# A change to a kernel

A Trainium2 kernel in raw Bass. Each change is traced through the code before it is run; then its result is given, and at the end why.

## The inputs

From the reference program:

~~~python
D_MODEL = 1024
BATCH = 1
SEQ = 256
DEPTH = 1
EPS = 1e-6
CONV_WIDTH = D_MODEL
CONV_K = 3
GDN_HEADS = 8
GDN_DK = 128
GDN_DV = 128
GDN_CONV_K = 4
GDN_CHUNK = 64
GDN_QK = GDN_HEADS * GDN_DK
GDN_VW = GDN_HEADS * GDN_DV
D_FF = 256 * ((8 * D_MODEL // 3 + 255) // 256)
FFN_CONV_K = 3
IN_SPLITS = (CONV_WIDTH, CONV_WIDTH, CONV_WIDTH, GDN_QK, GDN_QK, GDN_VW, GDN_VW, GDN_HEADS, GDN_HEADS, D_MODEL, D_MODEL)
IN_WIDTH = sum(IN_SPLITS)
N_HEADS_A = 8
HEAD_DIM_A = 64
ROPE_DIM_A = HEAD_DIM_A // 4
NOPE_DIM_A = HEAD_DIM_A - ROPE_DIM_A
KV_RANK = 128
IDX_HEADS = 8
IDX_DIM = 32
IDX_ROPE_DIM = IDX_DIM // 4
TOPK_MAX = 256
N_HEADS_B = 8
HEAD_DIM_B = 64
WIDTH_A = N_HEADS_A * HEAD_DIM_A
WIDTH_B = N_HEADS_B * HEAD_DIM_B
MIX_WIDTH = WIDTH_A + WIDTH_B
Q_BLOCK = 128
ROPE_THETA = 500000.0
PEER_HEADS = 8
N_KEYS = 128
N_EXPERTS = N_KEYS * N_KEYS
PEER_KEY_DIM = 128
PEER_TOPK = 16
PEER_CHUNK = 128
IN_COLS = sum(IN_SIZES)
_drawn_inputs = setup_inputs
def setup_inputs(seed=0):
    out = dict(first_inputs(seed))
    for name, value in second_inputs(seed + 1).items():
        if name != "x":
            out[name + "_2"] = value
    return out
def setup_inputs(seed=0):
    import zlib
    import numpy as np
    out = dict(_drawn_inputs(seed))
    spreads = {}
    factors = {'gdn_norm_g': 5.913,
     'norm_ffn_g': 3.335,
     'g_mix_2': 2.732,
     'g_kv_2': 7.882,
     'g_out_a_2': 8.0,
     'g_out_b_2': 8.0,
     'g_ffn_2': 5.813}
    for name, (base, spread) in spreads.items():
        noise = np.random.default_rng([zlib.crc32(name.encode()), seed]).standard_normal(out[name].shape)
        drawn = base * np.exp(spread * noise) if base else spread * noise
        out[name] = jnp.asarray(drawn.astype(out[name].dtype))
    for name, factor in factors.items():
        out[name] = (out[name] * factor).astype(out[name].dtype)
    return out
~~~

## The kernel

This version passes the check below. Parts that the changes do not touch are left out, as marked.

~~~python
from contextlib import ExitStack
import numpy as np
import concourse.bass as bass
from concourse import mybir
F32 = mybir.dt.float32
U32 = mybir.dt.uint32
I32 = mybir.dt.int32
ALU = mybir.AluOpType
ACT = mybir.ActivationFunctionType
AX = mybir.AxisListType
P = 128
S = 256
NT = S // P
D = 1024
KT = D // P
H = 8
# ... lines 17 to 19 left out
TAKE, PK = 64, 16
# ... lines 21 to 23 left out
FF = 2816
FT = FF // P
BANK = 512
LEVELS = 7
BLK = 16
LEVEL0 = 4
BIG = 1e30
C_ID, C_ONE = 0, P
C_OFF = 2 * P
C_STRICT = C_OFF + (LEVELS - LEVEL0) * P
C_INCL = C_STRICT + P
C_CAUS = C_INCL + P
C_NEG = C_CAUS + NT * S
C_SEL = C_NEG + NT * S
C_IOTA = C_SEL + H * P
C_BLK = C_IOTA + 16
C_EYE = C_BLK + P // BLK
C_HALF = C_EYE + BLK
C_END = C_HALF + 2
def constant_table():
    j = np.arange(P)[:, None]
    i = np.arange(P)[None, :]
    t = np.zeros((P, C_END), np.float32)
    t[:, C_ID:C_ID + P] = i == j
    t[:, C_ONE:C_ONE + P] = 1.0
    for s in range(LEVEL0, LEVELS):
        w = 1 << s
        t[:, C_OFF + (s - LEVEL0) * P:C_OFF + (s - LEVEL0 + 1) * P] = (j // (2 * w) == i // (2 * w)) & (j // w != i // w)
    t[:, C_STRICT:C_STRICT + P] = i > j
    t[:, C_INCL:C_INCL + P] = i >= j
    key = np.arange(S)[None, :]
    for n in range(NT):
        seen = key <= n * P + j
        t[:, C_CAUS + n * S:C_CAUS + (n + 1) * S] = seen
        t[:, C_NEG + n * S:C_NEG + (n + 1) * S] = np.where(seen, 0.0, -BIG)
    for h in range(H):
        t[h, C_SEL + h * P:C_SEL + (h + 1) * P] = 1.0
    t[:, C_IOTA:C_IOTA + 16] = np.arange(16)
    t[:, C_BLK:C_EYE] = j // BLK == np.arange(P // BLK)
    t[:, C_EYE:C_HALF] = j % BLK == np.arange(BLK)
    t[:, C_HALF:C_END] = (j // BLK) % 2 == np.arange(2)
    return t
VEC = {}
_rows = 0
for _name, _n in (("norm_mix_g", 8), ("conv_a_w", 24), ("gdn_conv_w", 96), ("ffn_conv_w", 132), ("norm_ffn_g", 8),
                  ("g_mix_2", 8), ("g_kv_2", 1), ("g_out_a_2", 4), ("g_out_b_2", 4), ("gdn_norm_g", 1), ("c_2", 8)):
    VEC[_name] = (_rows, _n)
    _rows += _n
VROWS = _rows
VT = -(-VROWS // P)
VEC_PIECES = []
for _name, (_row, _n) in VEC.items():
    _done = 0
    while _done < _n:
        _m = min(_n - _done, P - (_row + _done) % P)
        VEC_PIECES.append((_name, _row + _done, _m, _done))
        _done += _m
VEC_DMAS = len(VEC_PIECES) + 4
SETS = NT * P
NS = 3
UPS = FT // 2
INPUTS = """x norm_mix_g w_in conv_a_w gdn_conv_w gdn_A_log gdn_dt_bias gdn_norm_g w_a_out w_b_out w_o norm_ffn_g
w_up ffn_conv_w w_down norm_final_g c_2 positions_2 w_ada_2 b_ada_2 g_mix_2 w_in_2 g_kv_2 w_uk_2 w_uv_2 b_forget_2
g_out_a_2 g_out_b_2 w_out_2 g_ffn_2 w_peer_q_2 peer_keys1_2 peer_keys2_2 peer_u_2 peer_v_2 g_final_2""".split()
SEMAPHORES = """const_in vec_in x_in row_in eps_done vt_ready vt_done rt_done xn_done tr_done hTa hTd pair_ready silu_done
ab_ready ab_dve ab_act gates_done gt_ready gt_done sq_done sum_ready sqrt_done qk_done row_ready row_done qd_done
dexp_done eg_done tok_ready tok_done kk_ready kk_done pick_done blk_done sub_ready sub_used xt_done xx_ready loff_done lq_ready lq_used ld_ready x_done u_ready u_done w_ready
w_done s1_ready s1_done ws_ready vn_done o_ready o_done osq_done osum_ready osqrt_done y_done mix_done wo_ready x1_done
up_silu act_done down_ready x2_done fin_done out_done dve_chain act_chain pool_chain
c_done acc_zero acc_in ada_used small_in ffg_in fin_row_in angle_done sin_done lat_rt lat_done rope_done
score_used fb_dve fb_act cum_done lg_done exp_done pv_ready orow_done oss_done piece_used
wout_ready x3_done best_done soft_done eid_done gelu_done weight_done dot_done vsum_done
wuk_zero diag_done pe_used half_done x_final final_done h2_done""".split()
class Chain:
    def __init__(self, eng, sem):
        self.eng, self.sem, self.n = eng, sem, 0
    def __call__(self, ins):
        ins.then_inc(self.sem, 1)
        self.n += 1
    def wait(self):
# ... lines 104 to 109 stand in the diff
def att_heads(pr):
    return (4 * (pr % 2) + pr // 2, 4 * (pr % 2) + pr // 2 + 2)
def pair_table():
    names = ("h0a h0b tok0 fb0 key qb0a idx0 qb0b sc0a sc0b sc0c sc0d kb0a kb0b lg00 lg01 qa0 lg02 pT00 kn0 va0 lg03 pT01 pT02 qr0 pT03 vb0 "
             "lg04 lg05 pT04 lg06 pT05 lg07 h1a h1b pT06 pT07 mb0 ma0 tok1 g0a g0b pq00 ks00a ks00b fb1 pq01 ks01a ks01b pq02 ks02a ks02b pq03 ks03a ks03b "
             "idx1 qb1a qb1b sc1a sc1b kb1a kb1b sc1c sc1d qa1 kn1 va1 vb1 | "
             "lg10 lg11 qr1 pT10 lg12 pT11 lg13 pT12 lg14 pT13 lg15 pT14 lg16 pT15 lg17 pT16 pT17 mb1 ma1 g1a g1b "
             "pq10 ks10a ks10b pq11 ks11a ks11b pq12 ks12a ks12b pq13 ks13a ks13b").split()
    turns = [len(range(b, PAIR0, 4)) for b in range(4)]
    table, wide, at = {}, 4, PAIR0
    for name in names:
        if name == "|":
            wide = 2
            continue
        b = at % 4 if wide == 4 else len(table) % 2
        table[name] = (at, b, turns[b])
        turns[b] += 1
        at += 1
    return table
PAIR = pair_table()
ON_DVE = tuple(range(232, 254, 2))
ON_PE = [n for n in range(SETS) if n not in ON_DVE]
PE_AT = {n: i for i, n in enumerate(ON_PE)}
MOD0 = 44 + 2 * (UPS - 1)
def up_pair(m, g):
    return 44 + 2 * m + g + (9 if m == UPS - 1 else 0)
ADA_AT = {1: [0], 2: [1, 2], 3: [3], 4: [4, 5], 5: [6], 6: [7, 8], 7: [9], 8: [10, 11]}
def lag(n):
    return PK + min(max((n - 40) // 8, 0), 8)
def behind(n):
    return min(max(n - lag(n), 0), SETS)
def gather_order():
    order, v = [], 0
    for n in range(SETS):
        while v < behind(n):
            order.append(("v", v))
            v += 1
        order.append(("u", n))
    return order + [("v", n) for n in range(v, SETS)]
ORDER = gather_order()
PLACE = {who: g for g, who in enumerate(ORDER)}
JOIN = {SLOTS: 1, 192: 10}
def slot_table():
    free, table, held, known = list(range(SLOTS)), [], {}, SLOTS
    for g in range(2 * SETS):
        for _ in range(JOIN.get(g, 0)):
            free.insert(known - SLOTS if g == SLOTS else known - SLOTS - 1, known)
            known += 1
        i = free.pop(0)
        free.append(i)
        turn, before = held.get(i, (0, None))
        table.append((i, turn, before))
        held[i] = (turn + 1, g)
    return table
GATHER = slot_table()
def weight_blocks(A):
    w_in = A["w_in"][0].rearrange("(k p) n -> p k n", p=P)
    at = {"bg": 0, "cg": 1024, "xv": 2048, "q": 3072, "k": 4096, "v": 5120, "z": 6144, "ga": 7184, "gb": 8208}
    out = []
    count = {}
    def add(name, src, k, n, signal, by):
        count[signal] = count.get(signal, 0) + by
        out.append((name, src, k, n, signal, count[signal]))
    def inp(name, half):
        c = at[name] + half * BANK
        add(name, w_in[:, :, c:c + BANK], KT, BANK, "pair_ready", 2)
    for name in ("q", "k", "v"):
        inp(name, 0), inp(name, 1)
    add("ab", w_in[:, :, 7168:7184], KT, 16, "ab_ready", 1)
    inp("z", 0), inp("z", 1)
    for half in range(2):
        for name in ("cg", "xv", "bg"):
            inp(name, half)
    for name in ("ga", "gb"):
        inp(name, 0), inp(name, 1)
    for name, w in (("wa", "w_a_out"), ("wb", "w_b_out"), ("wo", "w_o")):
        for half in range(2):
            src = A[w][0].rearrange("(k p) n -> p k n", p=P)[:, :, half * BANK:(half + 1) * BANK]
            add(name, src, KT, BANK, *(("wo_ready", 3 if half == 0 else 1) if name == "wo" else ("pair_ready", 2)))
    up = A["w_up"][0].rearrange("(k p) (g n) -> p k g n", p=P, g=2)
# ... lines 190 to 225 left out
def program(nc, A, out):
    ctx = ExitStack()
    with ctx:
# ... lines 229 to 240 left out
        stat = sb("stat", [P, 48])
# ... lines 242 to 246 left out
        arena = sb("arena", [P, 110 * 256])
# ... lines 248 to 265 left out
        DT, LT, X, XT, Vb = (heads16(62 + 8 * i) for i in range(5))
# ... lines 267 to 328 left out
        gsoft = region(103, NT * P).rearrange("p (t c) -> p t c", t=NT)
# ... lines 330 to 365 left out
        def _(sp):
            sp.dma_start(x[:, :, :], A["x"][0].rearrange("(t p) d -> p t d", p=P)).then_inc(s["x_in"], 16)
            sp.dma_start(cst[:, :], A["consts"][:, :]).then_inc(s["const_in"], 16)
            for name, row, m, r0 in VEC_PIECES:
# ... lines 370 to 375 left out
                t, r = divmod(row, P)
# ... lines 377 to 384 left out
            for i, (name, src, k, cols, _, _) in enumerate(blocks):
# ... lines 386 to 428 left out
        def _(pe):
# ... lines 430 to 569 left out
            for lv in range(LEVELS - LEVEL0):
                for g in range(4):
# ... lines 572 to 575 left out
                    for e in range(4 * g, 4 * g + 4):
                        mm = nc.tensor.matmul(bank[4 + g][:, (e % 4) * P:(e % 4 + 1) * P], Loff[:, e, :], X[:, e, :],
# ... lines 578 to 693 left out
            def by_token(t, name, cols):
                o = claim_bank(f"{name}{t}")
                if t == 0:
                    weights(at[name])
                    for k in range(KT):
                        mm = nc.tensor.matmul(o[:, 0:2 * cols], hT[:, k, tiles_of[t]], slot(at[name])[:, k, :],
                                              start=k == 0, stop=k == KT - 1)
                else:
                    for half in range(2):
                        w = landed_piece(PIECE[name] + half)
                        for k in range(KT):
                            mm = nc.tensor.matmul(o[:, half * cols:(half + 1) * cols], hT[:, k, tiles_of[t]], w[:, k, :],
# ... lines 706 to 827 left out
            def until(tick):
                while summed[0] < behind(tick - 3):
# ... lines 830 to 833 left out
                    t, c = divmod(n, P)
# ... lines 835 to 969 left out
        def _(act):
            chain = Chain(act, s["act_chain"])
            A_ = nc.scalar.activation
            def norm_stats(n, ready, count):
                act.wait_ge(s[ready], count)
                for t in range(NT):
                    if t:
                        chain.wait()
                    chain(A_(spare if ready == 'x_final' else xn[:, t, :], x[:, t, :], ACT.Square, accum_out=stat[:, t:t + 1]))
                chain.wait()
                A_(stat[:, 4:6], stat[:, 0:2], ACT.Sqrt, scale=1.0 / D, bias=eps[:, 0:1]).then_inc(s["rt_done"], 1)
            def tile_stats(t, ready, each=2):
                act.wait_ge(s[ready], each * (t + 1))
                chain(A_(spare if ready == 'x_final' else xn[:, t, :], x[:, t, :], ACT.Square, accum_out=stat[:, t:t + 1]))
                chain.wait()
                A_(stat[:, 4 + t:5 + t], stat[:, t:t + 1], ACT.Sqrt, scale=1.0 / D, bias=eps[:, 0:1]).then_inc(s["rt_done"], 1)
# ... lines 986 to 1041 left out
            for p in range(28, 36):
                evac(p, sga if p < 32 else sgb, 2 * ((p - 28) % 4), ACT.Sigmoid)
                if p == 29:
                    for g in range(4):
                        act.wait_ge(s["xx_ready"], g + 1)
                        A_(X[:, 4 * g:4 * g + 4, :], bank[4 + g][:, :], ACT.Copy).then_inc(s["x_done"], 1)
# ... lines 1048 to 1060 left out
            for n in range(4):
                t, g = divmod(n, 2)
# ... lines 1063 to 1096 left out
            def copy_bank(name, dst, cols, scale=1.0, func=ACT.Copy, first=0, free=True):
                act.wait_ge(s["pair_ready"], filled(name))
                src = bank_of(name)[:, first:first + cols]
                if len(dst.shape) == 3:
                    src = src.rearrange("p (a c) -> p a c", a=dst.shape[1])
                elif len(dst.shape) == 4:
# ... lines 1103 to 1110 left out
            def latent_stats(t):
                emptied(act, f"tok{t}")
                chain(A_(rls[0][:, 0, 0, :], tokp[:, 0:P], ACT.Square, accum_out=stat[:, 8 + t:9 + t]))
                chain.wait()
                A_(stat[:, 10 + t:11 + t], stat[:, 8 + t:9 + t], ACT.Sqrt, scale=1.0 / P, bias=eps[:, 0:1]).then_inc(s["lat_rt"], 1)
# ... lines 1116 to 1143 left out
            def branch_stats(t, br):
                c = 2 * t + 1 - br
                act.wait_ge(s["orow_done"], c + 1)
                chain(A_(rls[0].rearrange("p r u s -> p (r u s)")[:, 0:BANK], xn[:, t, br * BANK:(br + 1) * BANK], ACT.Square,
                         accum_out=stat[:, 16 + c:17 + c]))
                chain.wait()
                A_(stat[:, 20 + c:21 + c], stat[:, 16 + c:17 + c], ACT.Sqrt, scale=1.0 / BANK, bias=eps[:, 0:1]).then_inc(s["oss_done"], 1)
# ... lines 1151 to 1158 left out
            def soften(head):
                t, h = divmod(head, H)
                mine = gsoft[:, t, h * PK:(h + 1) * PK]
                act.wait_ge(s["best_done"], head + 1)
                A_(mine, mine, ACT.Exp).then_inc(s["soft_done"], 1)
            def activate(head):
                t, h = divmod(head, H)
                cols = slice(h * PK, (h + 1) * PK)
                act.wait_ge(s["dot_done"], (head + 1) * PK)
                A_(wgt[:, t, cols], dots[:, t, cols], ACT.Gelu).then_inc(s["gelu_done"], 1)
            laid, ticks = [0], [0]
            def until(tick):
                while ticks[0] < tick:
                    m = ticks[0]
                    ticks[0] += 1
                    head = m // PK - 1
                    if m % PK == 1 and 0 <= head < 2 * H:
                        activate(head)
                        if head + 1 < 2 * H:
                            soften(head + 1)
                    while laid[0] < behind(m - 2):
                        n = laid[0]
                        laid[0] += 1
                        t, c = divmod(n, P)
# ... lines 1183 to 1186 left out
                        act.wait_ge(s["weight_done"], n // PK + 1)
# ... lines 1188 to 1293 left out
            A_(stat[:, 5:6], amax[:, 2:3], ACT.Sqrt, scale=1.0 / D, bias=amax[:, 3:4]).then_inc(s["rt_done"], 1)
        @block.vector
        def _(dve):
            chain = Chain(dve, s["dve_chain"])
            V = nc.vector
            def norm_rows(n):
                dve.wait_ge(s["rt_done"], n + 1)
                chain(V.reciprocal(stat[:, 6:8], stat[:, 4:6]))
                chain.wait()
                for t in range(NT):
                    V.tensor_scalar(xn[:, t, :], x[:, t, :], stat[:, 6 + t:7 + t], None, ALU.mult).then_inc(s["xn_done"], 1)
# ... lines 1305 to 1382 left out
            chain(V.reciprocal(small[:, 7, :], small[:, 7, :]))
# ... lines 1384 to 1393 left out
            for n, buf in ((0, qT), (1, kT)):
                flat = buf.rearrange("p f s -> p (f s)")
                for b in range(4):
                    dve.wait_ge(s["sqrt_done"], 4 * n + b + 1)
                    c = slice(b * BANK, (b + 1) * BANK)
                    chain(V.reciprocal(rn[:, c], rn[:, c]))
# ... lines 1400 to 1490 left out
            for n in range(8):
# ... lines 1492 to 1497 left out
                elif t == 0:
# ... lines 1499 to 1508 left out
            for lv in range(LEVELS - LEVEL0):
                for g in range(4):
# ... lines 1511 to 1514 left out
                    if lv < LEVELS - LEVEL0 - 1:
                        chain(V.tensor_tensor(X[:, c, :], X[:, c, :], src, ALU.subtract))
# ... lines 1517 to 1525 left out
            for b in range(4):
                dve.wait_ge(s["osqrt_done"], b + 1)
                c = slice(b * BANK, (b + 1) * BANK)
                chain(V.reciprocal(rn[:, c], rn[:, c]))
# ... lines 1530 to 1542 left out
            def inverse_root(t, n):
                dve.wait_ge(s["rt_done"], n)
                chain(V.reciprocal(stat[:, 6 + t:7 + t], stat[:, 4 + t:5 + t]))
# ... lines 1546 to 1554 left out
            for t in range(NT):
                inverse_root(t, 2 + t)
                V.tensor_scalar(xn[:, t, :], x[:, t, :], stat[:, 6 + t:7 + t], None, ALU.mult).then_inc(s["xn_done"], 1)
# ... lines 1558 to 1586 left out
            def finish_block(t):
# ... lines 1588 to 1592 left out
                V.scalar_tensor_tensor(out=x[:, t, :], in0=x[:, t, :], scalar=stat[:, 6 + t:7 + t], in1=nfg,
# ... lines 1594 to 1596 left out
                V.tensor_scalar(xn[:, t, :], x[:, t, :], stat[:, 6 + t:7 + t], None, ALU.mult).then_inc(s["xn_done"], 1)
# ... lines 1598 to 1617 left out
            def rotate_tok(t):
# ... lines 1619 to 1627 left out
                chain(V.reciprocal(stat[:, 12 + t:13 + t], stat[:, 10 + t:11 + t]))
                chain.wait()
                V.tensor_scalar(latn, tokp[:, 0:P], stat[:, 12 + t:13 + t], None, ALU.mult).then_inc(s["lat_done"], 1)
# ... lines 1631 to 1669 left out
                n = (t + 1) * P
                chain(V.tensor_tensor(work[:, 0:n], score[:, 0:n], neg[t], ALU.add))
                chain.wait()
            def take_round(t):
                part = work[:, 0:(t + 1) * P]
                chain(V.max(top8[:, :], part))
                chain.wait()
                chain(V.match_replace(part, top8[:, :], part, FAR))
                chain.wait()
            def mask_taken(t):
                n = (t + 1) * P
                chain(V.tensor_scalar(negA[:, 0:n], work[:, 0:n], -2e38, BIG, ALU.is_le, ALU.mult))
                chain.wait()
                chain(V.scalar_tensor_tensor(out=negA[:, 0:n], in0=negA[:, 0:n], scalar=-BIG, in1=neg[t], op0=ALU.add, op1=ALU.add))
                chain.wait()
            def mask_logits(t, unit):
                ring, n, name = (4, 2)[t], (t + 1) * P, f"lg{t}{unit}"
                dve.wait_ge(s["pair_ready"], filled(name))
                if unit >= ring:
                    dve.wait_ge(s["pair_ready"], filled(f"pT{t}{unit - ring}"))
                for f in range(2):
                    m = 2 * (UNITS * t + unit) + f
                    ins = V.tensor_tensor_reduce(lgs[t][:, unit % ring, f, :], bank_of(name)[:, f * n:(f + 1) * n],
                                                 neg[t] if unit < 4 else negA[:, 0:n], -1.0, -FAR, ALU.add, ALU.min, amax[:, m:m + 1])
                    if f:
                        ins.then_inc(empties(name), 1)
            def branch_rows(t, br):
                c = 2 * t + 1 - br
                dve.wait_ge(s["pv_ready"], 4 * (c + 1))
                dve.wait_ge(s["exp_done"], 8 * (c + 1))
                b = 2 * br + t
                chain(V.reciprocal(ssum[:, 32 + b * H:32 + (b + 1) * H], ssum[:, b * H:(b + 1) * H]))
                chain.wait()
                V.tensor_tensor(xn[:, t, br * BANK:(br + 1) * BANK].rearrange("p (h n) -> p h n", h=H),
                                bank[(4, 2)[t] + br][:, :].rearrange("p (h n) -> p h n", h=H),
                                ssum[:, 32 + b * H:32 + (b + 1) * H].unsqueeze(2).to_broadcast([P, H, 64]),
                                ALU.mult).then_inc(s["orow_done"], 1)
            def branch_norm(t, br):
                c = 2 * t + 1 - br
                dve.wait_ge(s["oss_done"], c + 1)
                dve.wait_ge(s["orow_done"], c + 1)
                chain(V.reciprocal(stat[:, 24 + c:25 + c], stat[:, 20 + c:21 + c]))
                chain.wait()
                part = xn[:, t, br * BANK:(br + 1) * BANK]
                V.tensor_scalar(part, part, stat[:, 24 + c:25 + c], None, ALU.mult).then_inc(s["xn_done"], 1)
            def gain_evac(t):
                name, c = f"ma{t}", VEC["g_out_a_2"][0]
                dve.wait_ge(s["pair_ready"], filled(name))
                V.tensor_tensor(hT[:, 0:4, t * P:(t + 1) * P], bank_of(name)[:, :].rearrange("p (k c) -> p k c", k=4),
                                vec[:, c:c + 4].unsqueeze(2).to_broadcast([P, 4, P]), ALU.mult).then_inc(empties(name), 1)
            def gated_add(t, ready, counts, gate, done, banks):
                for n in range(2):
                    c = slice(n * BANK, (n + 1) * BANK)
                    dve.wait_ge(s[ready], counts[n])
                    chain(V.tensor_tensor(gated[:, n, :], bank[banks[n]][:, :], modb[:, gate, c], ALU.mult))
                    chain.wait()
                    V.tensor_tensor(x[:, t, c], x[:, t, c], gated[:, n, :], ALU.add).then_inc(s[done], 1)
            def peer_rows(t):
                dve.wait_ge(s["x3_done"], 2 * t + 2)
                inverse_root(t, 8 + t)
                for n in range(2):
                    c = slice(n * BANK, (n + 1) * BANK)
                    chain(V.scalar_tensor_tensor(out=xn[:, t, c], in0=x[:, t, c], scalar=stat[:, 6 + t:7 + t],
                                                 in1=modb[:, 2, c], op0=ALU.mult, op1=ALU.mult))
                    chain.wait()
                    V.tensor_tensor(xn[:, t, c], xn[:, t, c], modb[:, 1, c], ALU.add).then_inc(s["xn_done"], 1)
            def peer_evac(t):
                name = f"g{t}b"
                dve.wait_ge(s["pair_ready"], filled(name))
                V.tensor_copy(hT[:, 4:8, t * P:(t + 1) * P],
                              bank_of(name)[:, :].rearrange("p (k c) -> p k c", k=4)).then_inc(empties(name), 1)
            def route(head, step):
                t, h = divmod(head, H)
                cols = slice(h * PK, (h + 1) * PK)
                halves = range(2)
                first, second = slice(0, 8), slice(8, PK)
                sums = cand[:, 0, :]
                flat = [hot[:, half * S:(half + 1) * S].rearrange("p (j a) -> p j a", a=PK) for half in halves]
                def scores(half):
                    return scr[t][:, half, h, :]
# ... lines 1750 to 1816 stand in the diff
                                       op0=ALU.mult, op1=ALU.mult).then_inc(s["weight_done"], 1)
            def finish(t):
                dve.wait_ge(s["x_final"], 2 * t + 2)
                inverse_root(t, 10 + t)
                dve.wait_ge(s["fin_row_in"], 16)
                V.scalar_tensor_tensor(out=x[:, t, :], in0=x[:, t, :], scalar=stat[:, 6 + t:7 + t], in1=gfin,
                                       op0=ALU.mult, op1=ALU.mult).then_inc(s["final_done"], 1)
            dotted = [0]
            def until(tick):
                while dotted[0] < min(tick, SETS):
# ... lines 1827 to 1837 stand in the diff
                    if n == P + 52:
                        finish(0)
                    if c == 0:
                        dve.wait_ge(s["h2_done"], t + 1)
                    slot_of, filling, _ = GATHER[PLACE["u", n]]
                    dve.wait_ge(g_in[slot_of], 16 * (filling + 1))
                    V.tensor_tensor_reduce(gring[slot_of], h2[t], gring[slot_of], 1.0, 0.0, ALU.mult, ALU.add,
                                           dots[:, t, c:c + 1]).then_inc(s["dot_done"], 1)
            finish_block(0)
            turn_evac("h0b", 0)
            finish_block(1)
            dve.wait_ge(s["act_done"], UPS)
            chain(V.memset(krp[:, :, :], 0.0))
            dve.wait_ge(s["sin_done"], 1)
            rotate_tok(0)
            forget_logits(0)
            dve.wait_ge(s["ffg_in"], 48)
            chain(V.scalar_tensor_tensor(out=modb[:, 2, :], in0=modb[:, 2, :], scalar=1.0, in1=gffn, op0=ALU.add, op1=ALU.mult))
            dve.wait_ge(s["pair_ready"], filled("key"))
            V.tensor_copy(keysT[:, :], bank_of("key")[:, 0:P]).then_inc(empties("key"), 1)
            forget_sums(0)
            for j in range(4):
                index_sum(0, j)
            mask_scores(0)
            take_round(0)
            mask_logits(0, 0)
            take_round(0)
            mask_logits(0, 1)
            for _ in range(3):
                take_round(0)
            rotate_q(0)
            mask_logits(0, 2)
            for _ in range(3):
                take_round(0)
            mask_taken(0)
            mask_logits(0, 3)
            mask_logits(0, 4)
            mask_logits(0, 5)
            branch_rows(0, 1)
            mask_logits(0, 6)
            branch_norm(0, 1)
            mask_logits(0, 7)
            turn_evac("h1b", 1)
            branch_rows(0, 0)
            branch_norm(0, 0)
            gain_evac(0)
            gated_add(0, "wout_ready", (1, 2), 0, "x3_done", (6, 7))
# ... lines 1885 to 1891 stand in the diff
            forget_sums(1)
            until(4)
            index_sum(1, 0)
            index_sum(1, 1)
            until(8)
            index_sum(1, 2)
            index_sum(1, 3)
            mask_scores(1)
            for n in range(2):
                until(11 + 3 * n)
                take_round(1)
            until(18)
            rotate_q(1)
            until(att_tick(0) + 1)
            for unit in range(UNITS):
                until(att_tick(unit) + 1)
                if unit == 4:
                    mask_taken(1)
                mask_logits(1, unit)
                if unit == 6:
                    branch_rows(1, 1)
                if unit < 3:
                    until(att_tick(unit) + 2)
                    take_round(1)
                    until(att_tick(unit) + 3)
                    take_round(1)
            until(att_tick(UNITS - 1) + 3)
            branch_norm(1, 1)
            until(att_tick(UNITS + 1) + 1)
            branch_rows(1, 0)
            until(att_tick(UNITS + 1) + 3)
            branch_norm(1, 0)
            until(T_TURN + 1)
            gain_evac(1)
            until(T_WOUT + 10)
            gated_add(1, "wout_ready", (3, 4), 0, "x3_done", (2, 3))
            until(T_WOUT + 12)
            peer_rows(1)
            until(T_QUERY - 1)
            peer_evac(1)
            until(SETS)
            expert_weights(2 * H - 1)
            for i, n in enumerate(ON_DVE):
                t, c = divmod(n, P)
                slot_of, filling, _ = GATHER[PLACE["v", n]]
                dve.wait_ge(g_in[slot_of], 16 * (filling + 1))
                dve.wait_ge(s["weight_done"], n // PK + 1)
                if i == 0:
                    ins = V.tensor_scalar(vacc, gring[slot_of], wgt[:, t, c:c + 1], None, ALU.mult)
                else:
                    dve.wait_ge(s["vsum_done"], i)
                    ins = V.scalar_tensor_tensor(out=vacc, in0=gring[slot_of], scalar=wgt[:, t, c:c + 1], in1=vacc,
                                                 op0=ALU.mult, op1=ALU.add)
                ins.then_inc(s["vsum_done"], 1)
            dve.wait_ge(s["vsum_done"], len(ON_DVE))
            chain(V.tensor_tensor(vacc, vacc, modb[:, 3, :], ALU.mult))
            chain.wait()
            chain(V.tensor_tensor(x[:, 1, :], x[:, 1, :], vacc, ALU.add))
            chain.wait()
            dve.wait_ge(s["half_done"], 1)
            for n in range(2):
                c = slice(n * BANK, (n + 1) * BANK)
                if n:
                    dve.wait_ge(s["pe_used"], len(ON_PE))
                chain(V.tensor_tensor(gated[:, n, :], bank[n][:, :], modb[:, 3, c], ALU.mult))
                chain.wait()
                V.tensor_tensor(x[:, 1, c], x[:, 1, c], gated[:, n, :], ALU.add).then_inc(s["x_final"], 1)
            dve.wait_ge(s["x_final"], 4)
            inverse_root(1, 11)
            dve.wait_ge(s["fin_row_in"], 16)
            for n in range(2):
                c = slice(n * BANK, (n + 1) * BANK)
                V.scalar_tensor_tensor(out=x[:, 1, c], in0=x[:, 1, c], scalar=stat[:, 7:8], in1=gfin[:, c],
                                       op0=ALU.mult, op1=ALU.mult).then_inc(s["final_done"], 1)
        @block.gpsimd
        def _(pool):
            G = nc.gpsimd
            pool.wait_ge(s["const_in"], 16)
            rows = ident.rearrange("p (b r) -> p r b", r=BLK).unsqueeze(3).to_broadcast([P, BLK, P // BLK, BLK])
            G.tensor_tensor(same_row.rearrange("p r (b i) -> p r b i", i=BLK), rows, rows, ALU.mult).then_inc(s["pick_done"], 1)
# ... lines 1972 to 1998 left out
            for g in range(2 * SETS):
                phase, n = ORDER[g]
                t, c = divmod(n, P)
# ... lines 2002 to 2004 left out
                elif g == 4:
                    pool.wait_ge(s["pair_ready"], filled("pq01"))
                elif g == 8:
                    pool.wait_ge(s["pair_ready"], filled("pq03"))
                elif g == SLOTS:
                    pool.wait_ge(s["h2_done"], 1)
                elif g in JOIN:
                    pool.wait_ge(s["pair_ready"], filled("ks13b"))
                if phase == "u" and n % PK == 0:
                    pool.wait_ge(s["eid_done"], n // PK + 1)
                if before is not None:
# ... lines 2016 to 2018 left out
                    elif m in ON_DVE:
# ... lines 2020 to 2038 left out
~~~

## The check

Each version is built for the chip and then run in the instruction-level simulator with its race detector on. The run must end, and the outputs must be finite and agree with the reference within bounds. A version can fail by a data race, a semaphore race, a deadlock, NaN or inf, wrong values, a read of memory that it has not written, or a refusal by the build. The simulator fills memory that was never written with NaN and refuses most reads of bytes that still belong to an earlier tile. The race detector takes semaphore waits and drains, with what follows from them, as order. Queue order serves between TensorE's matmuls and transposes, except in the row-tile case below; on another engine it does not order a compute instruction's write after an earlier compute instruction's read, whatever the distance. It also counts as data races, when nothing orders them, two engines on one PSUM bank and 32-partition quadrant, reads included; two matmuls from different row tiles of one tiling mode into one bank and quadrant; and two Pool instructions in which different Q7 cores both read or both write the same 16 partitions, the cores being counted from each operand's start partition. A wait on an engine's compute instruction covers its earlier compute instructions. Most reads of SBUF or PSUM bytes last written under another tensor's name are refused, padding included.

## Change 1, to the kernel above

~~~diff
--- before.py
+++ after.py
@@ -104,6 +104,7 @@
         self.eng.wait_ge(self.sem, self.n)
 PAIR0 = 75
 UNITS = 8
+STEPS = 17
 T_TURN, T_WOUT, T_QUERY = 62, 64, 81
 def att_tick(step):
     return 20 + 4 * step
@@ -1750,67 +1751,82 @@
                 if step == 0:
                     emptied(dve, f"ks{t}{h // 2}a")
                     emptied(dve, f"ks{t}{h // 2}b")
+                    chain.wait()
                     for half in halves:
                         chain(V.max(top[:, half, first], scores(half)))
+                if step == 1:
                     chain.wait()
                     for half in halves:
                         chain(V.max_index(topi[:, half, first], top[:, half, first], scores(half)))
-                    chain.wait()
-                if step == 1:
+                if step == 2:
+                    chain.wait()
                     for half in halves:
                         chain(V.match_replace(scores(half), top[:, half, first], scores(half), FAR))
+                if step == 3:
                     chain.wait()
                     for half in halves:
                         chain(V.max(top[:, half, second], scores(half)))
-                    chain.wait()
-                if step == 2:
+                if step == 4:
+                    chain.wait()
                     for half in halves:
                         chain(V.max_index(topi[:, half, second], top[:, half, second], scores(half)))
                     chain(V.tensor_tensor(sums.rearrange("p (a b) -> p a b", a=PK), top[:, 0, :].unsqueeze(2).to_broadcast([P, PK, PK]),
                                           top[:, 1, :].unsqueeze(1).to_broadcast([P, PK, PK]), ALU.add))
+                if step == 5:
                     chain.wait()
                     chain(V.tensor_copy(topf[:, 0:2, :], topi[:, 0:2, :]))
-                if step == 3:
                     chain(V.max(best[:, first], sums))
+                if step == 6:
                     chain.wait()
                     chain(V.max_index(bpos[:, first], best[:, first], sums))
+                if step == 7:
                     chain.wait()
                     chain(V.match_replace(sums, best[:, first], sums, FAR))
-                    chain.wait()
-                if step == 4:
+                if step == 8:
+                    chain.wait()
                     chain(V.max(best[:, second], sums))
+                if step == 9:
                     chain.wait()
                     chain(V.max_index(bpos[:, second], best[:, second], sums))
                     V.tensor_scalar(gsoft[:, t, cols], best[:, 0:PK], best[:, 0:1], None, ALU.subtract).then_inc(s["best_done"], 1)
+                if step == 10:
                     chain.wait()
                     chain(V.tensor_scalar(babu[:, 0, 0:PK], bpos[:, 0:PK], 4, None, ALU.logical_shift_right))
                     chain(V.tensor_scalar(babu[:, 1, 0:PK], bpos[:, 0:PK], 15, None, ALU.bitwise_and))
-                    chain.wait()
-                if step == 5:
+                if step == 11:
+                    chain.wait()
                     chain(V.tensor_copy(babf[:, :, 0:PK], babu[:, :, 0:PK]))
+                if step == 12:
                     chain.wait()
                     iota = cst[:, C_IOTA:C_IOTA + PK].unsqueeze(1).to_broadcast([P, PK, PK])
                     for half in halves:
                         chain(V.tensor_tensor(flat[half], babf[:, half, 0:PK].unsqueeze(2).to_broadcast([P, PK, PK]), iota, ALU.is_equal))
+                if step == 13:
                     chain.wait()
                     for half in halves:
                         chain(V.tensor_tensor(flat[half], flat[half], topf[:, half, :].unsqueeze(1).to_broadcast([P, PK, PK]), ALU.mult))
-                    chain.wait()
-                if step == 6:
+                if step == 14:
+                    chain.wait()
                     for half in halves:
                         chain(V.tensor_reduce(pick[:, half, 0:PK], flat[half], AX.X, ALU.add))
+                if step == 15:
                     chain.wait()
                     chain(V.scalar_tensor_tensor(out=pick[:, 0, 0:PK], in0=pick[:, 0, 0:PK], scalar=float(P), in1=pick[:, 1, 0:PK],
                                                  op0=ALU.mult, op1=ALU.add))
+                if step == 16:
                     chain.wait()
                     V.tensor_copy(eid[:, t, cols], pick[:, 0, 0:PK]).then_inc(s["eid_done"], 1)
+            def softmax_sum(head, step):
+                t, h = divmod(head, H)
+                if step == 0:
+                    dve.wait_ge(s["soft_done"], head + 1)
+                    chain(V.tensor_reduce(stat[:, 32 + h:33 + h], gsoft[:, t, h * PK:(h + 1) * PK], AX.X, ALU.add))
+                else:
+                    chain.wait()
+                    chain(V.reciprocal(stat[:, 40 + h:41 + h], stat[:, 32 + h:33 + h]))
             def expert_weights(head):
                 t, h = divmod(head, H)
                 cols = slice(h * PK, (h + 1) * PK)
-                dve.wait_ge(s["soft_done"], head + 1)
-                chain(V.tensor_reduce(stat[:, 32 + h:33 + h], gsoft[:, t, cols], AX.X, ALU.add))
-                chain.wait()
-                chain(V.reciprocal(stat[:, 40 + h:41 + h], stat[:, 32 + h:33 + h]))
                 chain.wait()
                 dve.wait_ge(s["gelu_done"], head + 1)
                 V.scalar_tensor_tensor(out=wgt[:, t, cols], in0=gsoft[:, t, cols], scalar=stat[:, 40 + h:41 + h], in1=wgt[:, t, cols],
@@ -1827,11 +1843,16 @@
                     n = dotted[0]
                     dotted[0] += 1
                     t, c = divmod(n, P)
-                    if n < 7:
-                        route(1, n)
-                    elif PK <= n + 1 and (n + 1) // PK < 2 * H - 1 and (n + 1) % PK < 7:
-                        route((n + 1) // PK + 1, (n + 1) % PK)
-                    if n > PK and n % PK == 3:
+                    if n < 4:
+                        for step in (range(11), (11, 12), (13, 14), (15, 16))[n]:
+                            route(1, step)
+                    if n >= PK + 3 and (n - 3) % PK == 0:
+                        route((n - 3) // PK, STEPS - 1)
+                    if n >= 4 and 2 <= (n - 4) // PK + 2 < 2 * H:
+                        route((n - 4) // PK + 2, (n - 4) % PK)
+                    if n % PK in (8, 9):
+                        softmax_sum(n // PK, n % PK - 8)
+                    if n > PK and n % PK == 2:
                         expert_weights(n // PK - 1)
                     if n == P + 36:
                         gated_add(0, "pe_used", (P, P), 3, "x_final", (6, 7))
@@ -1885,7 +1906,7 @@
             peer_rows(0)
             peer_evac(0)
             rotate_tok(1)
-            for step in range(7):
+            for step in range(STEPS):
                 route(0, step)
             forget_logits(1)
             until(2)
~~~

### Trace

1. Hunks in order.
- Hunk 1 adds `STEPS = 17`.
- Hunk 2 splits `route` from 7 steps into 17 (buffers `top`, `topi`, `cand`, `best`, `bpos`, `babu`, `babf`, `hot`, `pick`, `eid`; semaphores `dve_chain`, `best_done`, `eid_done`). It also moves the softmax sum and reciprocal (`stat` columns 32 to 47, `soft_done`) into `softmax_sum`.
- Hunk 3 changes the tick schedule inside the DVE `until`: which head and step of `route`, when `softmax_sum` runs, and `expert_weights` at remainder 2 in place of 3.
- Hunk 4 makes head 0 run `range(STEPS)`.

2. Does each split step still wait for its producers? Steps 1 to 16 each open with `chain.wait()`. Step 5 waits, then copies `topi` to `topf` and takes `V.max(best[:, first], sums)`. Both inputs come from step 4, whose instructions are all chained. Step 9 chains `max_index`, then issues the unchained subtract that reads `best`. That subtract needs `best[:, first]` (step 5) and `best[:, second]` (step 8), both covered by step 9's opening wait. Step 11 waits for `babu`, step 12 for `babf`, step 13 for `flat`, step 14 for the products, and step 15 for `pick`. In a straight run of steps 0 to 16 the data order holds.

3. Do unchained instructions leave a write after a read open across heads? Step 9's subtract reads `best`, and the next head writes `best` in its step 5. Between them stand chained instructions of step 10 and later waits, and a wait on a later DVE instruction covers the earlier one. Step 16's copy reads `pick[:, 0, 0:PK]`. For heads 0 and 1 the next writer of `pick` is step 14 of the following head, many chained waits later. Those two heads are safe.

4. First ticks of the schedule. At n = 0 head 1 runs steps 0 to 10, at n = 1 steps 11 and 12, at n = 2 steps 13 and 14, at n = 3 steps 15 and 16. `eid_done` is then 2. Pool waits `eid_done >= n // PK + 1`, so 1 at u0 and 2 at u16. DVE reaches n = 3 needing only dots 0 to 2, which belong to head 0. No cycle.

5. From n = 4, `route((n - 4) // PK + 2, (n - 4) % PK)` runs. n = 4 is head 2 step 0, n = 18 is head 2 step 14, n = 19 is head 2 step 15, n = 20 is head 3 step 0. Step 16 of head 2 therefore belongs at n = 20 or at least after step 15 at n = 19. The line for step 16 is `if n >= PK + 3 and (n - 3) % PK == 0: route((n - 3) // PK, STEPS - 1)`. At n = 19 this gives `route(1, 16)`. Head 1 is already finished, and the call stands before `route(2, 15)` in the same tick.

6. What the DVE queue holds at n = 19, in order:
- `chain.wait()`, then `V.tensor_copy(eid[:, 0, 16:32], pick[:, 0, 0:PK]).then_inc(s["eid_done"], 1)`. This is not chained, so `dve_chain` does not count it.
- `chain.wait()` of step 15. Its target is unchanged, the count left by step 14, so it passes at once and says nothing of the copy.
- `scalar_tensor_tensor(out=pick[:, 0, 0:PK], in0=pick[:, 0, 0:PK], ...)`, which overwrites what the copy reads.

Does anything order that write after the copy's read? Nothing between them waits on `eid_done`. Queue order on the Vector engine is no order for the check. The Trainium skill's Vector engine page also warns that the gap between DVE instructions is not a visibility fence, though what it measured there is read after write. So this pair on `pick` inside DVE itself is unordered, on every schedule.

7. The same copy also rewrites `eid[:, 0, 16:32]`. Pool was released for those columns by `eid_done >= 2` from n = 3, and it gathers u16 to u31 and later v16 to v31 from them. DVE at n = 19 has waited `g_in` only for gathers up to u18. Could the rest be ordered? The copy waits only on `dve_chain`, and Pool takes no wait on this rewrite until u32 asks for `eid_done >= 3`. Slot reuse waits (partly left out) may order some later reads after dots past 19, but they cannot place the write after index reads Pool makes when running ahead. A second race on `eid` is open.

8. Values. At n = 19 `pick[:, 0]` holds head 2's first half index, not yet times 128 plus the second half. Head 1's v gathers would then fetch wrong experts. For head 2, Pool's u32 waits `eid_done >= 3`, met by the n = 19 increment. The first write of `eid[:, 0, 32:48]` is `route(2, 16)` at n = 35, and DVE reaches n = 35 only after the dots of 32 to 34, which need u32 to u34. So u32 reads indices of head 2 before they were written. Whether those bytes lie in a fresh tensor is in left-out lines. This comes later in time than n = 19.

9. Middle and last trips. At n = 35 the calls are `route(2, 16)` then `route(3, 15)`, the same pattern. The last are n = 227 with `route(14, 16)` beside `route(15, 15)`, and n = 243 with `route(15, 16)`. `eid_done` counts 2 at n = 3 and 16 by n = 227, so u240, which asks for 16, is released. The Pool wait does not deadlock.

10. `softmax_sum` and `expert_weights`. Ticks 8 and 9 of each 16 serve head n // 16. ACT's `soften(head + 1)` comes at its tick m % 16 == 1 with head = m // 16 - 1, so at m = 17 it softens head 1 and DVE needs it at n = 24. `expert_weights(0)` at n = 18 waits `gelu_done >= 1`, fed by `dot_done >= 16`, already issued. `stat` 40 + h is written at tick 9 and read at the next block's tick 2, after further chained waits. Head 15 sums at n = 248 and 249, before the final `expert_weights(15)`. `stat` 32 + h of head 8 is rewritten at n = 136, after head 0's weights at n = 18. These close.

11. Head 0 under `range(STEPS)` runs all 17 steps, and nothing there changes its results.

12. Weighing. The off-by-one head and tick of step 16 is the fault. Unordered on every schedule is the pair at n = 19: the unchained copy reading `pick` against step 15's write of `pick`, together with the rewrite of `eid` under Pool's gathers. The read of head 2's unwritten indices at u32 comes later and ranks second, and wrong values rank behind both. The forecast is a data race.

Verdict before the run: it fails with a data race (chance of passing: 3 in 100).

### Result

The version failed with a data race.

~~~text
RaceCondition: Single-core race (core 0)
WRITE(arena) without proper synchronization with prior op READ(arena) that updates g_in9 to 32, but this WRITE only waited on g_in9 >= 16.
Prior Instruction I-8348 :  PL DMACopy out=[dt.float32@wr2_set+1024:[[4096, 128], [1, 1024]]] in=[dt.float32@in_peer_u_2_set:[[1024, 16384], [1, 1024]], dt.uint32@arena_set+26131:[[28160, 128], [1, 1]], R[Pool_last_index_8346]] queue=qPoolDynamic mode=Copy oob_is_err=True cce_op=AluOpType.bypass single_packet=False ant_dge_precooked=False  update:S[g_in9]+=16
Current Instruction I-6803 : DVE TensorCopy wait:S[dve_chain]>=578 out=[dt.uint32@arena_set+26128:[[28160, 128], [1, 16]]] in=[dt.float32@arena_set+25984:[[28160, 128], [1, 16]]]  update:S[eid_done]++1
~~~

## Trying a fix

Step 7 found it. `I-6803`, a DVE `TensorCopy` rewriting 16 words from `arena` 26128, likely head 1's `eid`, meets `I-8348` reading word 26131. That gather raises `g_in9` to 32; the copy had 16. Finish head h at n = 16h - 12, capped below `2 * H`.

~~~diff
--- before.py
+++ after.py
@@ -1847,6 +1847,6 @@
                         for step in (range(11), (11, 12), (13, 14), (15, 16))[n]:
                             route(1, step)
-                    if n >= PK + 3 and (n - 3) % PK == 0:
-                        route((n - 3) // PK, STEPS - 1)
+                    if n >= PK + 4 and (n - 4) % PK == 0 and (n - 4) // PK + 1 < 2 * H:
+                        route((n - 4) // PK + 1, STEPS - 1)
                     if n >= 4 and 2 <= (n - 4) // PK + 2 < 2 * H:
                         route((n - 4) // PK + 2, (n - 4) % PK)
~~~

Heads 2 to 15 now run step 16 once each, at n = 20 to 228, after their step 15 and before the next head's step 0. `pick` is next written at step 14, behind chained waits, and `eid_done` still ends at 16. Each `eid` block is written before Pool is released to it. The cap excludes n = 244. Head 8 now starts at n = 100, so left-out bank ticks or buffer overlaps remain the main risk. Chance of passing: 86 in 100.

The patched version passed the check.

The run confirms the repaired placement of step 16 and clears the fear about head 8 at n = 100, a guess about left-out lines; that the rewritten block was head 1's `eid` also rested on them, though the message's `S[eid_done]++1` marks the copy as the one of `route`'s step 16. The patch cures the fault and keeps all 17 steps, with no added wait; for heads 2 to 14 step 16 shares its tick with the next head's step 0. The patched version was not run on a chip.

## Why change 1 failed

The deciding rule is that an overwrite must be ordered after Pool's earlier index read. It comes from the check and the message. Before the change `route` wrote each head's `eid` once, in its last step, together with the increment that released Pool. A chip would be harmed, by the code: head 1's ids become head 2's uncombined `pick`, and `eid_done` reaches 3 before head 2's ids exist.

The trace in hindsight. The forecast was right. Steps 5 and 7 decided it: the extra `route(1, 16)`, and DVE having waited only "for gathers up to u18".

Step 12 names both races at n = 19 and puts the `pick` pair foremost. Of the two, the copy's own write to `eid` comes earlier in the queue than step 15's write to `pick`, and that copy is the instruction reported. Step 2 is false in "Both inputs come from step 4": the first eight entries of each half of `topi` come from step 1. Earlier chained waits cover them, so nothing turned on it.

The result settles step 7's doubt whether slot waits order all of Pool's reads: they do not. The `pick` race follows from the printed waits but was not reported. The early release in step 8 also follows from the code; whether the bytes were unwritten rested on left-out lines. The patched version has none of the three: head 2's copy at n = 20 follows step 15, and `pick` is next rewritten at n = 34.

To carry over. When a staged routine is re-spread over loop ticks and one stage gets its own index formula, compute head and stage for the first and last trips of both calls; check that the last stage follows its producer, runs once per head, and releases the consumer only for the head just written.
